# A change to a kernel

A Trainium2 kernel in raw Bass. Each change is traced through the code before it is run; then its result is given, and at the end why.

## The inputs

From the reference program:

~~~python
D_MODEL = 1024
BATCH = 1
SEQ = 256
DEPTH = 2
N_MEM = 256
N_MIXERS = 2
N_CONV_LAYERS = (DEPTH + 1) // 2
N_NSA_LAYERS = DEPTH // 2
CONV_WIDTH = 3
NSA_HEADS = 16
NSA_HEAD_DIM = D_MODEL // NSA_HEADS
NSA_KV_GROUPS = 4
NSA_HPG = NSA_HEADS // NSA_KV_GROUPS
CMP_BLOCK = 32
CMP_STRIDE = 16
CMP_HIDDEN = 2 * NSA_HEAD_DIM
SEL_BLOCK = 64
SEL_TOPK = 16
SEL_FORCE = 1.0e4
WINDOW = 512
Q_BLOCK = 128
XATTN_HEADS = 4
XATTN_HEAD_DIM = 128
XATTN_WIDTH = XATTN_HEADS * XATTN_HEAD_DIM
MIX_WIDTH = D_MODEL + XATTN_WIDTH
CONV_IN_WIDTH = 3 * D_MODEL + XATTN_WIDTH
NSA_IN_WIDTH = (NSA_HEADS * NSA_HEAD_DIM + 6 * NSA_KV_GROUPS * NSA_HEAD_DIM
                + 3 * NSA_HEADS + XATTN_WIDTH)
FFN_HIDDEN = ((8 * D_MODEL + 3 * 256 - 1) // (3 * 256)) * 256
REL_BUCKETS = 32
REL_MAX_DIST = 128
RMS_EPS = 1e-6
NEG = -1e30
kernel_name = "hybrid_shortconv_nsa_interleaved"
_drawn_inputs = setup_inputs
def setup_inputs(seed: int = 0) -> dict:
    key = jax.random.key(seed)
    ks = jax.random.split(key, 24)
    nrm = lambda k, shape, fan_in: jax.random.normal(k, shape, jnp.float32) * (fan_in ** -0.5)
    gain = lambda k, shape: 1.0 + 0.1 * jax.random.normal(k, shape, jnp.float32)
    return {
        "x": jax.random.normal(ks[0], (BATCH, SEQ, D_MODEL), jnp.float32),
        "mem": jax.random.normal(ks[1], (BATCH, N_MEM, D_MODEL), jnp.float32),
        "norm_mix_g": gain(ks[2], (DEPTH, D_MODEL)),
        "norm_mem_g": gain(ks[3], (DEPTH, D_MODEL)),
        "norm_ffn_g": gain(ks[4], (DEPTH, D_MODEL)),
        "norm_final_g": gain(ks[5], (D_MODEL,)),
        "w_in_conv": nrm(ks[6], (N_CONV_LAYERS, D_MODEL, CONV_IN_WIDTH), D_MODEL),
        "conv_w": nrm(ks[7], (N_CONV_LAYERS, CONV_WIDTH, D_MODEL), CONV_WIDTH),
        "w_in_nsa": nrm(ks[8], (N_NSA_LAYERS, D_MODEL, NSA_IN_WIDTH), D_MODEL),
        "cmp_pos_k": 0.1 * jax.random.normal(ks[9], (N_NSA_LAYERS, CMP_BLOCK, NSA_HEAD_DIM), jnp.float32),
        "cmp_w1_k": nrm(ks[10], (N_NSA_LAYERS, CMP_BLOCK * NSA_HEAD_DIM, CMP_HIDDEN), CMP_BLOCK * NSA_HEAD_DIM),
        "cmp_w2_k": nrm(ks[11], (N_NSA_LAYERS, CMP_HIDDEN, NSA_HEAD_DIM), CMP_HIDDEN),
        "cmp_pos_v": 0.1 * jax.random.normal(ks[12], (N_NSA_LAYERS, CMP_BLOCK, NSA_HEAD_DIM), jnp.float32),
        "cmp_w1_v": nrm(ks[13], (N_NSA_LAYERS, CMP_BLOCK * NSA_HEAD_DIM, CMP_HIDDEN), CMP_BLOCK * NSA_HEAD_DIM),
        "cmp_w2_v": nrm(ks[14], (N_NSA_LAYERS, CMP_HIDDEN, NSA_HEAD_DIM), CMP_HIDDEN),
        "rel_bias": 0.5 * jax.random.normal(ks[15], (REL_BUCKETS, NSA_HEADS), jnp.float32),
        "w_mem_kv": nrm(ks[16], (DEPTH, D_MODEL, 2 * XATTN_WIDTH), D_MODEL),
        "w_out": nrm(ks[17], (DEPTH, MIX_WIDTH, D_MODEL), MIX_WIDTH),
        "w_ffn_in": nrm(ks[18], (DEPTH, D_MODEL, 2 * FFN_HIDDEN), D_MODEL),
        "w_ffn_out": nrm(ks[19], (DEPTH, FFN_HIDDEN, D_MODEL), FFN_HIDDEN),
    }
def setup_inputs(seed=0):
    import zlib
    import numpy as np
    out = dict(_drawn_inputs(seed))
    spreads = {}
    factors = {'norm_mem_g': 5.544,
     'cmp_pos_k': 64.0,
     'cmp_pos_v': 3.762,
     'cmp_w1_k': 4.014,
     'cmp_w2_k': 3.787,
     'rel_bias': 2.959}
    for name, (base, spread) in spreads.items():
        noise = np.random.default_rng([zlib.crc32(name.encode()), seed]).standard_normal(out[name].shape)
        drawn = base * np.exp(spread * noise) if base else spread * noise
        out[name] = __import__('jax').numpy.asarray(drawn.astype(out[name].dtype))
    for name, factor in factors.items():
        out[name] = (out[name] * factor).astype(out[name].dtype)
    return out
~~~

## The kernel

This version passes the check below. Parts that the changes do not touch are left out, as marked.

~~~python
from contextlib import ExitStack
import numpy as np
import concourse.bass as bass
from concourse import mybir
ALU = mybir.AluOpType
ACT = mybir.ActivationFunctionType
AX_X = mybir.AxisListType.X
F32 = mybir.dt.float32
F32R = mybir.dt.float32r
P = 128
D, S, M = 1024, 256, 256
KT = D // P
TT = S // P
XH = 4
H, G, HPG, DK = 16, 4, 4, 64
MIXT = (D + XH * P) // P
FT = 2816 // P
# ... lines 18 to 23 left out
AHEAD = 5
# ... lines 25 to 32 left out
PARTS = [("mem_k0", 4), ("mem_v0", 4), ("xq0", 4), ("conv", 3 * KT), ("out0", MIXT), ("ffn0", 3 * FT - 1),
         ("mem_k1", 5), ("mem_v1", 4), ("cmp_k", 2), ("kq0", 3), ("w1_k", 2), ("cmp_v", 2), ("q0", 3), ("w1_v", 2),
         ("gates", 1), ("nat_v", 4), ("kq1", 6), ("xq1", 4), ("out1", MIXT), ("ffn1", 3 * FT)]
START, TOTAL = {}, 0
for _name, _count in PARTS:
    START[_name] = TOTAL
    TOTAL += _count
COUNT = dict(PARTS)
LAST_DOWN = [START["mem_k1"] + 2, START["ffn1"] + 3 * FT - 1]
KEY_CHUNKS = [[START["mem_k0"] + a for a in range(XH)], [START["mem_k1"] + a for a in (0, 1, 3, 4)]]
MEM_UNITS = [("mem", a, t) for a in range(XH) for t in range(TT)]
NSA_UNITS = [[("nsa", g, t, a) for t in range(TT) for a in range(HPG)] for g in range(G)]
UNITS = MEM_UNITS + NSA_UNITS[0] + NSA_UNITS[1] + MEM_UNITS + NSA_UNITS[2] + NSA_UNITS[3]
FIRST_UNIT = [0, len(MEM_UNITS), len(UNITS)]
DRAIN = 5
OUT_ORDER = [list(range(MIXT)), [0, 1, 2, 3, 8, 9, 10, 11, 4, 5, 6, 7]]
def halves(items, starts):
    return [(r + half, item + (half,)) for item, r in zip(items, starts) for half in range(2)]
def by_step(pairs):
# ... lines 52 to 58 stand in the diff
]
def steps_of(layer):
    first, end = FIRST_UNIT[layer], FIRST_UNIT[layer + 1]
    return [(n, BESIDE[layer].get(n - first, [])) for n in range(first, end + DRAIN)]
def is_unit(layer, n):
    return FIRST_UNIT[layer] <= n < FIRST_UNIT[layer + 1]
def makes_output(n):
    return UNITS[n][2] == TT - 1 if UNITS[n][0] == "mem" else UNITS[n][3] == HPG - 1
def outputs_before(n, kind=None):
    return sum(makes_output(m) and kind in (None, UNITS[m][0]) for m in range(n))
def values_through(n):
    return sum(UNITS[m][0] == "nsa" or makes_output(m) for m in range(n + 1))
def keys_of(n):
    return TT if UNITS[n][0] == "mem" else 2 * (UNITS[n][2] + 1)
def build(nc, stream, xT, memT, gains, conv_w, cmp_pos, cmp_w2, rel_bias, dist_fwd, ident, outT):
    table_dram = nc.dram_tensor("bias_by_distance", (H, 2 * S), F32, kind="Internal").ap()
    with ExitStack() as ctx:
# ... lines 76 to 84 left out
        n_hi = sb("n_hi", [P, KT, S], F32R)
        n_lo = sb("n_lo", [P, KT, S], F32R)
# ... lines 87 to 92 left out
        mem_rstd = sb("mem_rstd", [P, M])
        rstd_sq = sb("rstd_sq", [P, S])
        rcol = sb("rcol", [P, 3, TT])
# ... lines 96 to 98 left out
        idt = sb("idt", [P, P])
# ... lines 100 to 103 left out
        bias_c = sb("bias_c", [P, TT, H, NC])
        pos = sb("pos", [P, 2, CS])
        w2 = sb("w2", [P, 2, P])
        xq = sb("xq", [P, XH, S])
        mk = sb("mk", [P, XH, M])
        mv = sb("mv", [P, 2, XH * P])
# ... lines 110 to 116 left out
        v_nat = sb("v_nat", [P, TT, 2, G, DK])
        gate = sb("gate", [P, TT, 3, H])
        c_sb = v_nat[:, 0].rearrange("p b g d -> p b (g d)")
        conv = v_nat[:, 1].rearrange("p b g d -> p b (g d)")
# ... lines 121 to 128 left out
        pcT = sb("pcT", [P, G * TT, P])
        att = sb("att", [P, 3, 2, S])
        probT = sb("probT", [P, 2, 4, P])
        xprobT = sb("xprobT", [P, 2, TT, P])
# ... lines 133 to 146 left out
        small_loaded = sem("small_loaded")
# ... lines 148 to 157 left out
        NORMS = ["mem0", "x0", "f0", "mem1", "x1", "f1", "end"]
# ... lines 159 to 161 left out
        rms_ready = sem("rms_ready")
# ... lines 163 to 168 left out
        rcol_copied = sem("rcol_copied")
        mk_copied = sem("mk_copied")
        tile_copied = sem("tile_copied")
        rows_copied = sem("rows_copied")
# ... lines 173 to 182 left out
        blocks_ready = sem("blocks_ready")
# ... lines 184 to 207 left out
        SUMMED = ["mem0", "x0", "f0", "x1", "f1", "end"]
# ... lines 209 to 213 left out
        def tile_target(part, j):
            if part.startswith("xq"):
                return xq[:, j], XSCALE
            if part == "q0":
                return q_sb[:, 1 + j], SCALE
            pair = int(part[-1])
# ... lines 220 to 253 left out
        def _(pool):
# ... lines 255 to 272 left out
            pool.wait_ge(rstd_ready, len(SUMMED))
# ... lines 274 to 277 left out
        def _(act):
# ... lines 279 to 284 left out
            def split_to(end):
                while split[0] < min(end, TOTAL):
                    c = split[0]
                    split_hi(c, c % RING, 16 * (c // RAW + 1), c >= RING)
                    split[0] += 1
            def split_loop(i, k, count):
                for _ in range(count):
                    c = split[0] + k[0]
                    split_hi(i * RING + c, c % RING, i * (16 * RING // RAW) + 16 * (c // RAW + 1))
                    k[0] += 1
            def copy_rows(part, outs, banks, factor):
                split_to(START[part] + 4 + AHEAD)
                act.wait_ge(chunk_done, START[part] + 4)
                for t, out in enumerate(outs):
                    nc.scalar.mul(out, bank[banks[t]][:], rcol[:, factor, t:t + 1]).then_inc(rows_copied, 1)
            def columns(k, factor):
                act.wait_ge(rcol_ready, k)
                nc.scalar.copy(rcol[:, factor], bank[7][:, 0:TT]).then_inc(rcol_copied, 1)
            def gained(name):
                src, hi = (mem, m_hi) if name.startswith("mem") else (h, n_hi)
                act.wait_ge(gain_loaded, 16)
                for m in range(KT):
                    if name == "mem0":
                        act.wait_ge(mem_loaded[m // (KT // 2)], 16)
                    elif name == "x0":
                        act.wait_ge(x_loaded, 16)
                    elif name != "mem1":
                        act.wait_ge(residual_added, KT // 2 * (SUMMED.index(name) - 2) + m // 2 + 1)
                    nc.scalar.mul(hi[:, m], src[:, m], gain[:, NORMS.index(name), m:m + 1]).then_inc(n_hi_ready, 1)
            def square(name):
                src, k = norm_source(name), SUMMED.index(name)
                for m in range(KT // 2):
                    if name == "mem0":
                        act.wait_ge(mem_loaded[1], 16)
                    elif name == "x0":
                        act.wait_ge(x_loaded, 16)
                    else:
                        act.wait_ge(residual_added, KT // 2 * (k - 2) + m + 1)
                    if m >= 2:
                        act.wait_ge(sq_added, ADDS * k + 1)
                    elif k:
                        act.wait_ge(sq_added, ADDS * (k - 1) + 2 + m)
                    nc.scalar.activation(sq[m % 2][:], src[:, 2 * m:2 * m + 2], ACT.Square).then_inc(sq_ready, 1)
            def root(name):
                k = SUMMED.index(name)
# ... lines 330 to 333 left out
                nc.scalar.activation(rms[:], bank[7][:, 0:S], ACT.Sqrt, bias=eps[:, 0:1],
                                     scale=1.0 / D).then_inc(rms_ready, 1)
# ... lines 336 to 347 left out
            def copy_turned(n):
                u = UNITS[n]
                act.wait_ge(turned, n + 1)
                if u[0] == "mem":
# ... lines 352 to 354 left out
                    out, blocks = xprobT[:, :, u[2]], TT
# ... lines 356 to 368 left out
            def attention(layer):
                chunk = START["out0"] if layer == 0 else START["kq1"]
                for n, beside in steps_of(layer):
                    split_to(chunk + AHEAD)
# ... lines 373 to 378 left out
                    for what, *which in beside:
                        if what == "cmp_scores":
# ... lines 381 to 383 left out
            def ffn(layer):
# ... lines 385 to 392 left out
                square(f"f{layer}")
                split_to(base + 1 + AHEAD)
                root(f"f{layer}")
                split_to(base + 2 + AHEAD)
                gate_silu(0, 0)
                hidden_hi(0, 0)
                split_to(base + 4 + AHEAD)
                gate_silu(1, 1)
                hidden_hi(1, 1)
                if layer == 0:
                    gained("mem1")
                split_to(base + 5 + AHEAD)
                with act.Fori(0, FFN_LOOPS) as i:
                    k = [0]
                    for j in (0, 1):
                        split_loop(i, k, 1)
                        gate_silu(i * 2 + (2 + j), j)
                        split_loop(i, k, 1)
                        hidden_hi(i * 2 + (2 + j), j)
                        split_loop(i, k, 1)
                split[0] += FFN_LOOPS * RING
                for f in (FT - 2, FT - 1):
# ... lines 415 to 420 stand in the diff
            gained("mem0")
            split_to(2)
# ... lines 423 to 435 stand in the diff
            split_to(START["conv"] + AHEAD)
            with act.Fori(0, KT // 2) as i:
                k = [0]
                for j in (0, 1):
                    split_loop(i, k, 2)
                    act.wait_ge(chunk_done, i * RING + (START["conv"] + 3 * j + 2))
                    nc.scalar.copy(c_sb[:, j], bank[j][:, 0:S]).then_inc(c_copied, 1)
                    split_loop(i, k, 1)
                    act.wait_ge(tok_ready, i * 2 + (j + 1))
                    nc.scalar.copy(mix_hi[:, bass.ds(i * 2 + j, 1)], conv[:, j:j + 1]).then_inc(tok_hi, 1)
            split[0] += 3 * KT
            act.wait_ge(table_stored, 16)
            attention(0)
            split_to(START["ffn0"] + AHEAD)
# ... lines 450 to 456 stand in the diff
            columns(2, 1)
            nc.scalar.mul(rcol[:, 2], bank[7][:, 0:TT], -1.0).then_inc(rcol_copied, 1)
            for kv, w1 in enumerate(("w1_k", "w1_v")):
                split_to(START[("cmp_k", "cmp_v")[kv]] + 2 + AHEAD)
                act.wait_ge(blocks_ready, kv + 1)
                nc.scalar.copy(r_hi[:], r_raw[:]).then_inc(blocks_hi, 1)
                split_to(START[w1] + 2 + AHEAD)
                act.wait_ge(chunk_done, START[w1] + 2)
                nc.scalar.activation(hmid[:, kv], bank[4][:, 0:G * NC], ACT.Silu).then_inc(hmid_ready, 1)
            split_to(START["gates"] + 1 + AHEAD)
            act.wait_ge(chunk_done, START["gates"] + 1)
            act.wait_ge(rcol_copied, 3)
            for t in range(TT):
# ... lines 470 to 476 stand in the diff
            square("end")
            for m in range(KT):
                nc.scalar.mul(mem[:, m], h[:, m], gain[:, NORMS.index("end"), m:m + 1]).then_inc(out_gained, 1)
                if m == 3:
                    root("end")
        @block.vector
        def _(dve):
            split = [0]
            steps = [0]
            def link(ins):
                steps[0] += 1
                ins.then_inc(dve_step, 1)
                dve.wait_ge(dve_step, steps[0])
# ... lines 490 to 493 left out
            def split_to(end):
                while split[0] < min(end, TOTAL):
                    split_lo(split[0], split[0] % RING)
                    split[0] += 1
            def split_loop(i, k, count):
                for _ in range(count):
                    c = split[0] + k[0]
                    split_lo(i * RING + c, c % RING)
                    k[0] += 1
# ... lines 503 to 513 left out
            def gained_lo(name, m):
                src, hi, lo = (mem, m_hi, m_lo) if name.startswith("mem") else (h, n_hi, n_lo)
                dve.wait_ge(gain_loaded, 16)
                if name == "x0":
                    dve.wait_ge(x_loaded, 16)
                elif not name.startswith("mem"):
                    dve.wait_ge(residual_added, KT // 2 * (SUMMED.index(name) - 2) + m // 2 + 1)
                dve.wait_ge(n_hi_ready, his[0] + 1)
                nc.vector.scalar_tensor_tensor(out=lo[:, m], in0=src[:, m],
                                               scalar=gain[:, NORMS.index(name), m:m + 1], in1=f32(hi[:, m]),
                                               op0=ALU.mult, op1=ALU.subtract).then_inc(n_lo_ready, 1)
                his[0] += 1
            def add_squares(name):
                k = SUMMED.index(name)
                dve.wait_ge(sq_ready, KT // 2 * k + 2)
                if k:
                    dve.wait_ge(sum_ready, k)
                nc.vector.tensor_tensor(sq_sum[:], sq[0][:], sq[1][:], ALU.add).then_inc(sq_added, 1)
                for m in (2, 3):
                    dve.wait_ge(sq_ready, KT // 2 * k + m + 1)
                    dve.wait_ge(sq_added, ADDS * k + m - 1)
                    nc.vector.tensor_tensor(sq_sum[:], sq_sum[:], sq[m % 2][:], ALU.add).then_inc(sq_added, 1)
                dve.wait_ge(sq_added, ADDS * k + 3)
                nc.vector.tensor_tensor(sq_sum[:, 0], sq_sum[:, 0], sq_sum[:, 1], ALU.add).then_inc(sq_added, 1)
            def inverse(name):
                k = SUMMED.index(name)
                dve.wait_ge(rms_ready, k + 1)
                nc.vector.reciprocal((mem_rstd if name == "mem0" else rstd)[:], rms[:]).then_inc(rstd_ready, 1)
                dve.wait_ge(rstd_ready, k + 1)
            def residual_and_gain(done, name):
                add_residual(done, 0)
                for b in range(4):
                    if b < 3:
                        add_residual(done, b + 1)
                    for m in (2 * b, 2 * b + 1):
                        if name != "end":
                            gained_lo(name, m)
                add_squares(name)
            tiles = [0]
            def copy_tile(c, out, scale):
                dve.wait_ge(chunk_done, c + 1)
# ... lines 555 to 563 stand in the diff
                nc.vector.tensor_tensor(mk[:, 2 * pair:2 * pair + 2], bank[4 + pair][:].rearrange("p (a m) -> p a m", a=2),
                                        mem_rstd[:, None].to_broadcast([P, 2, M]), ALU.mult).then_inc(mk_copied, 1)
            def largest(n):
                u, k, b = UNITS[n], n % 3, bank[4 + n % 2]
                dve.wait_ge(scores_ready, n + 1)
                if u[0] == "mem":
                    if n >= 3:
                        dve.wait_ge(turned, n - 2)
                    nc.vector.reduce_max(col[:, k, 0, 0:1], b[:, 0:M], AX_X, negate=True).then_inc(max_ready, 1)
                    return
                keys, head = (u[2] + 1) * P, u[1] * HPG + u[3]
                dve.wait_ge(turned, n - 2)
                link(nc.vector.tensor_tensor(att[:, k, :, 0:keys], b[:].rearrange("p (b s) -> p b s", b=2)[:, :, 0:keys],
# ... lines 577 to 599 left out
            def compressed(pair):
# ... lines 601 to 605 left out
                lcs = lc[:].rearrange("p (t o a) c -> p t o (a c)", t=TT, o=2)
                biases = bias_c[:, :, heads].rearrange("p t (o a) c -> p t o (a c)", o=2)
                for odd in range(2):
                    ins = nc.vector.tensor_tensor(lcs[:, :, odd], cmp_bank(odd)[:, 0:TT * HPG * NC].rearrange(
                        "p (t x) -> p t x", t=TT), biases[:, :, odd], ALU.add)
# ... lines 611 to 619 left out
                scaled = colc[:, 3].rearrange("p (t h) -> p t h", t=TT)
# ... lines 621 to 623 left out
            def attention(layer):
                chunk = START["out0"] if layer == 0 else START["kq1"]
                for n, beside in steps_of(layer):
# ... lines 627 to 630 left out
                    split_to(chunk + AHEAD)
                    if is_unit(layer, n - 1):
                        scale(n - 1)
                    for what, *which in beside:
                        if what == "tile" and which[-1]:
                            copy_tile(chunk, *tile_target(*which[:-1]))
                        elif what == "cmp_scores":
                            compressed(*which)
                        elif what == "cmp_turn":
# ... lines 640 to 644 left out
            def ffn(layer):
# ... lines 646 to 666 left out
                split_to(base + 1 + AHEAD)
                inverse(name)
                for f in (0, 1):
                    scale_gate_up(f, f, base + 2 + 2 * f)
                    split_to(base + 2 + 2 * f + AHEAD)
# ... lines 672 to 676 left out
                split_to(base + 5 + AHEAD)
                with dve.Fori(0, FFN_LOOPS) as i:
                    k = [0]
                    for j in (0, 1):
                        f = i * 2 + (2 + j)
                        split_loop(i, k, 1)
                        scale_gate_up(f, j, i * RING + (base + 5 + 3 * j + 2))
                        split_loop(i, k, 1)
                        hidden(f, j)
                        split_loop(i, k, 1)
                        hidden_lo(f, j)
                split[0] += FFN_LOOPS * RING
                for f in (FT - 2, FT - 1):
                    scale_gate_up(f, f % 2, base + 3 * f + 1)
# ... lines 691 to 696 stand in the diff
                gained_lo("mem0", m)
            split_to(2)
            add_squares("mem0")
# ... lines 700 to 718 stand in the diff
            with dve.Fori(0, KT // 2) as i:
                k = [0]
                done = [0]
                def chain(ins):
                    done[0] += 1
                    ins.then_inc(dve_step, 1)
                    dve.wait_ge(dve_step, i * per + (conv_steps + done[0]))
                for j in (0, 1):
                    ft = i * 2 + j
                    split_loop(i, k, 2)
                    dve.wait_ge(c_copied, ft + 1)
                    chain(nc.vector.tensor_tensor(vpad[:, j, 2:S + 2], bank[j][:, S:2 * S], c_sb[:, j], ALU.mult))
                    chain(nc.vector.tensor_tensor(vpad[:, j, 2:S + 2], vpad[:, j, 2:S + 2], rstd_sq[:], ALU.mult))
                    chain(nc.vector.tensor_scalar(conv[:, j], vpad[:, j, 0:S], taps[:, 0, bass.ds(ft, 1)], None, ALU.mult))
                    for tap in (1, 2):
                        chain(nc.vector.scalar_tensor_tensor(out=conv[:, j], in0=vpad[:, j, tap:tap + S],
# ... lines 735 to 743 stand in the diff
                    dve.wait_ge(tok_lo, ft + 1)
                assert done[0] == per
            steps[0] += per * (KT // 2)
            split[0] += 3 * KT
            attention(0)
# ... lines 749 to 757 stand in the diff
                    dve.wait_ge(chunk_done, START[part] + pair + 1)
                    link(nc.vector.tensor_tensor(silu[:, pair], bank[2 + pair][:, 0:S], rstd[:], ALU.mult))
                    for gg in range(2):
                        for half in range(2):
                            src = silu[64 * gg:64 * gg + 64, pair, CS * half:CS * (half + NC)]
                            at = slice(64 * half, 64 * half + 64)
                            ins = nc.vector.tensor_tensor(
                                r_raw[at, :, 2 * pair + gg], src.rearrange("p (c l) -> p l c", l=CS),
                                pos[at, kv, :, None].to_broadcast([64, CS, NC]), ALU.add)
                ins.then_inc(blocks_ready, 1)
            def blocks_low(kv):
                dve.wait_ge(blocks_hi, kv + 1)
# ... lines 770 to 786 stand in the diff
            for a in range(HPG):
                nc.vector.tensor_copy(vc[32 * a:32 * a + NC, :, a * DK:(a + 1) * DK],
                                      bank[5][0:NC, 0:G * DK].rearrange("p (g d) -> p g d", g=G))\
                    .then_inc(kvc_copied, 1)
            split_to(START["gates"] + 1 + AHEAD)
            dve.wait_ge(gate_exp, 1)
            link(nc.vector.tensor_scalar(gate[:], gate[:], 1.0, None, ALU.add))
            link(nc.vector.reciprocal(gate[:], gate[:]))
            split_to(START["nat_v"] + COUNT["nat_v"] + AHEAD)
            dve.wait_ge(bias_loaded, 16)
            dve.wait_ge(consts_set, CONSTS)
            for t in range(TT):
                last = (t + 1) * P - CB
# ... lines 800 to 805 left out
            split_to(START["ffn1"] + AHEAD)
            ffn(1)
            inverse("end")
# ... lines 809 to 813 left out
        def _(pe):
# ... lines 815 to 829 left out
            copied = [0]
            def project_tile(c, x_hi, x_lo, normed=None, half=None):
                if copied[0] >= 2:
                    pe.wait_ge(tile_copied, copied[0] - 1)
                project(c, c % RING, bank[copied[0] % 2][:, 0:S], x_hi, x_lo, normed, half)
                copied[0] += half != 0
            def project_tiles(part, x_hi, x_lo, normed=None):
                for n in range(COUNT[part]):
                    project_tile(START[part] + n, x_hi, x_lo, normed if n == 0 else None)
            def project_rows(part, x_hi, x_lo, banks):
                for j in range(4):
                    c = START[part] + j
                    slot = c % RING
                    pe.wait_ge(lo_ready, c + 1)
                    for kt in (2 * j, 2 * j + 1):
                        cols = slice(kt % 2 * 512, kt % 2 * 512 + 512)
                        for t in range(TT):
                            at = slice(t * P, t * P + P)
                            out = bank[banks[t]][:]
                            nc.tensor.matmul(out, x_hi[:, kt, at], w_hi[:, slot, cols], start=kt == 0, stop=False)
                            nc.tensor.matmul(out, x_lo[:, kt, at], w_hi[:, slot, cols], start=False, stop=False)
                            ins = nc.tensor.matmul(out, x_hi[:, kt, at], w_lo[:, slot, cols],
                                                   start=False, stop=kt == KT - 1)
                    ins.then_inc(chunk_done, 1)
            squares = [0]
            def sum_squares():
                k = squares[0]
                pe.wait_ge(sq_added, ADDS * (k + 1))
                if k:
                    pe.wait_ge(rms_ready, k)
                    pe.wait_ge(out_lo, outputs_before(FIRST_UNIT[(k - 1) // 2]))
                nc.tensor.matmul(bank[7][:, 0:S], ones[:], sq_sum[:, 0], start=True, stop=True).then_inc(sum_ready, 1)
                squares[0] += 1
            def accumulate(c, slot, x_hi, x_lo, first, last, half=None):
                pe.wait_ge(lo_ready, c + 1)
                for m in half_of(half):
                    ins = three_passes(bank[m // 2][:, m % 2 * S:m % 2 * S + S], slot, slice(m * P, m * P + P),
                                       x_hi, x_lo, first and m % 2 == 0, last, skip_group_check=True)
# ... lines 868 to 897 left out
            def values(n):
# ... lines 899 to 909 left out
                    return
                g, t, a = u[1:]
                if a == 0:
                    pe.wait_ge(pcT_copied, g // 2 + 1)
                    for half in range(2):
                        nc.tensor.matmul(bank[7][:, half * P:half * P + P], vc[:, g, half * P:half * P + P],
                                         pcT[:, g * TT + t], start=half == 0, stop=False, skip_group_check=True)
                for br in range(2):
                    for kt in range(t + 1):
                        last = a == HPG - 1 and br == 1 and kt == t
                        ins = nc.tensor.matmul(bank[7][DK * (a % 2):DK * (a % 2) + DK, a // 2 * P:a // 2 * P + P],
                                               v_nat[:, kt, br, g], probT[:, n % 2, br * (t + 1) + kt],
                                               start=False, stop=last, skip_group_check=True)
# ... lines 923 to 928 stand in the diff
                    for t in range(TT):
                        for a in range(HPG):
                            at, g = t * HPG + a, 2 * pair + odd
                            ins = nc.tensor.matmul(cmp_bank(odd)[:, at * NC:(at + 1) * NC], query(g, a, t),
                                                   kc[64 * odd:64 * odd + 64, g], start=True, stop=True)
                ins.then_inc(sc_ready, 1)
            def compressed_turn(pair):
                pe.wait_ge(pc_ready, pair + 1)
                for k in range(2 * TT):
                    odd, t = divmod(k, TT)
                    at = (t * 2 + odd) * HPG
                    ins = nc.tensor.transpose(bank[2][:, k * P:k * P + P],
                                              pc[:, at:at + HPG].rearrange("p h c -> p (h c)"), idt[:])
                ins.then_inc(pcT_ready, 1)
            def mix_out(layer, j, half=None):
                c, kt = START[f"out{layer}"] + j, OUT_ORDER[layer][j]
                if j == 0:
                    pe.wait_ge(tile_copied, copied[0])
                    pe.wait_ge(rows_copied, (3 if layer else 1) * TT)
# ... lines 948 to 954 left out
            def attention(layer):
                chunk, outs = (START["out0"] if layer == 0 else START["kq1"]), 0
                for n, beside in steps_of(layer):
# ... lines 958 to 963 left out
                    for what, *which in beside:
                        if what == "tile":
                            project_tile(chunk, n_hi, n_lo, half=which[-1])
# ... lines 967 to 969 left out
                        elif what == "cmp_scores":
# ... lines 971 to 978 left out
            def ffn(layer):
                base = START[f"ffn{layer}"]
                def gate_up(f, parity, c, slot, normed=None):
                    if not (layer == 0 and isinstance(f, int) and f < 2):
                        pe.wait_ge(up_scaled, f + (layer * FT - 1))
                    for j in range(2):
                        project(c + j, (slot + j) % RING, bank[4 + parity][:, j * S:j * S + S], n_hi, n_lo,
                                normed if j == 0 else None)
                def down(f, parity, c, slot, first=False, last=False):
                    pe.wait_ge(hid_lo_ready, f + (layer * FT + 1))
                    accumulate(c, slot % RING, hid_hi[:, parity], hid_lo[:, parity], first, last)
                gate_up(0, 0, base, base, NORMS.index(f"f{layer}"))
                sum_squares()
                gate_up(1, 1, base + 2, base + 2)
                down(0, 0, base + 4, base + 4, first=True)
# ... lines 994 to 998 left out
                for f in (FT - 2, FT - 1):
                    c = base + 3 * f - 1
                    gate_up(f, f % 2, c, c)
                    down(f - 1, (f - 1) % 2, c + 2, c + 2)
                if layer == 0:
                    pe.wait_ge(up_scaled, FT - 1)
                    memory_key(1, 0)
                    memory_key(1, 1)
                down(FT - 1, (FT - 1) % 2, LAST_DOWN[layer], LAST_DOWN[layer], last=True)
                if layer == 0:
                    pe.wait_ge(up_scaled, FT)
            def memory_key(layer, a, normed=None):
                c = KEY_CHUNKS[layer][a]
# ... lines 1012 to 1018 stand in the diff
                ins.then_inc(rcol_ready, 1)
            memory_key(0, 0, NORMS.index("mem0"))
            memory_key(0, 1)
# ... lines 1022 to 1033 stand in the diff
                project(c + 1, (slot + 1) % RING, bank[j][:, S:2 * S], n_hi, n_lo)
                project(c + 2, (slot + 2) % RING, bank[4 + j][:, 0:S], n_hi, n_lo)
            pe.wait_ge(tile_copied, copied[0])
            pe.wait_ge(mk_copied, 2)
            base = START["conv"]
            for j in (0, 1):
                conv_tile(j, base + 3 * j, base + 3 * j)
            with pe.Fori(1, KT // 2) as i:
                for j in (0, 1):
                    pe.wait_ge(tok_ready, i * 2 + (j - 1))
# ... lines 1044 to 1057 stand in the diff
                    project(c, c % RING, bank[2 + pair][:, 0:S], n_hi, n_lo, None if pair else normed)
            def hidden(kv, part):
                pe.wait_ge(blocks_lo, kv + 1)
                for j in range(2):
                    c = START[part] + j
                    pe.wait_ge(lo_ready, c + 1)
                    for l in range(8):
                        ll = 8 * j + l
                        ins = three_passes(bank[4][:, 0:G * NC], c % RING, slice(l * P, l * P + P),
                                           r_hi[:, ll].rearrange("p g c -> p (g c)"),
                                           r_lo[:, ll].rearrange("p g c -> p (g c)"), ll == 0, ll == CS - 1)
                    ins.then_inc(chunk_done, 1)
            raw_blocks("cmp_k", NORMS.index("x1"))
            columns(2, "x1", rstd)
            pe.wait_ge(rows_copied, 2 * TT)
            project_tiles("kq0", n_hi, n_lo)
            pe.wait_ge(mk_copied, 4)
            hidden(0, "w1_k")
            pe.wait_ge(blocks_ready, 1)
# ... lines 1077 to 1079 left out
            project_tiles("q0", n_hi, n_lo)
            hidden(1, "w1_v")
            c = START["gates"]
            pe.wait_ge(lo_ready, c + 1)
            for t in range(TT):
                at, out = slice(t * P, t * P + P), bank[6][:, t * 3 * H:(t + 1) * 3 * H]
                for kt in range(KT):
                    cols = slice(kt * 3 * H, (kt + 1) * 3 * H)
                    nc.tensor.matmul(out, n_hi[:, kt, at], w_hi[:, c % RING, cols], start=kt == 0, stop=False)
                    nc.tensor.matmul(out, n_lo[:, kt, at], w_hi[:, c % RING, cols], start=False, stop=False)
                    ins = nc.tensor.matmul(out, n_hi[:, kt, at], w_lo[:, c % RING, cols], start=False, stop=kt == KT - 1)
            ins.then_inc(chunk_done, 1)
            pe.wait_ge(hmid_ready, 2)
            pe.wait_ge(kvc_copied, 1)
            for g in range(G):
# ... lines 1095 to 1106 stand in the diff
def layout(x):
    def tiles(w):
        k, n = w.shape
        return w.reshape(k // P, P, n // P, P).transpose(2, 1, 0, 3).reshape(n // P, P, k)
    def rows(w):
        return w.reshape(4, 2, P, 512).transpose(0, 2, 1, 3).reshape(4, P, CHUNK)
    def by_input(w):
        return w.reshape(-1, P, CHUNK)
    conv, nsa = x["w_in_conv"][0], x["w_in_nsa"][0]
    kv0 = H * DK
    kvs = [nsa[:, kv0 + i * G * DK:kv0 + (i + 1) * G * DK] for i in range(6)]
    gates = nsa[:, kv0 + 6 * G * DK:kv0 + 6 * G * DK + 3 * H]
    q = nsa[:, :H * DK].reshape(D, G // 2, 2, HPG, DK).transpose(0, 1, 3, 2, 4).reshape(D, H * DK)
# ... lines 1120 to 1132 left out
    parts = {
        "conv": np.stack([c, u, b], 1).reshape(3 * KT, P, CHUNK),
        "xq0": tiles(conv[:, 3 * D:]), "xq1": tiles(nsa[:, -XH * P:]),
        "cmp_k": tiles(kvs[0]), "cmp_v": tiles(kvs[1]),
        "w1_k": w1(x["cmp_w1_k"][0]), "w1_v": w1(x["cmp_w1_v"][0]),
        "nat_v": rows(np.concatenate([kvs[3], kvs[5]], 1)), "gates": gate_chunk,
    }
    for i in range(2):
        parts[f"kq{i}"] = np.concatenate([tiles(kvs[2])[i:i + 1], tiles(kvs[4])[i:i + 1], tiles(q)[4 * i:4 * i + 4]])
        parts[f"mem_k{i}"] = tiles(x["w_mem_kv"][i][:, :XH * P])
        parts[f"mem_v{i}"] = rows(x["w_mem_kv"][i][:, XH * P:])
        parts[f"out{i}"] = by_input(x["w_out"][i])[OUT_ORDER[i]]
        parts[f"ffn{i}"] = ffn(i)
    parts["kq0"], parts["q0"] = parts["kq0"][:3], parts["kq0"][3:]
# ... lines 1147 to 1184 left out
~~~

## The check

Each version is built for the chip and then run in the instruction-level simulator with its race detector on. The run must end, and the outputs must be finite and agree with the reference within bounds. A version can fail by a data race, a semaphore race, a deadlock, NaN or inf, wrong values, a read of memory that it has not written, or a refusal by the build. The simulator fills memory that was never written with NaN and refuses most reads of bytes that still belong to an earlier tile.

## Change 1, to the kernel above

~~~diff
--- before.py
+++ after.py
@@ -52,7 +52,7 @@
     return {r: [item for at, item in pairs if at == r] for r, _ in pairs}
 BESIDE = [
     by_step([(r, ("out", j, half)) for j, r in enumerate([*range(KT), 9, 11, 12]) for half in range(2)]),
-    by_step([(0, ("cmp_scores", 0)), (2, ("cmp_turn", 0)), (13, ("cmp_scores", 1)), (15, ("cmp_turn", 1))]
+    by_step([(1, ("cmp_scores", 0)), (3, ("cmp_turn", 0)), (13, ("cmp_scores", 1)), (15, ("cmp_turn", 1))]
             + halves([("tile", "kq1", j) for j in range(6)], range(0, 12, 2))
             + halves([("tile", "xq1", j) for j in range(XH)], range(12, 20, 2))
             + halves([("out", j) for j in range(10)], [*range(20, 36, 2), 37, 39])),
@@ -415,6 +415,8 @@
                     split_to(base + 3 * f + 1 + AHEAD)
                     gate_silu(f, f % 2)
                     hidden_hi(f, f % 2)
+                if layer == 0:
+                    split_to(LAST_DOWN[0] + 1 + AHEAD)
             act.wait_ge(consts_set, 2)
             nc.scalar.activation(warm[:], eps[:], ACT.Sqrt)
             split_to(1)
@@ -423,13 +425,14 @@
             square("mem0")
             split_to(3)
             gained("x0")
-            square("x0")
             split_to(4)
             root("mem0")
-            split_to(AHEAD)
+            split_to(6)
+            square("x0")
+            split_to(START["mem_v0"] + 3)
+            columns(1, 0)
+            split_to(START["xq0"] + 3)
             root("x0")
-            split_to(START["xq0"] + 1)
-            columns(1, 0)
             act.wait_ge(rcol_copied, 1)
             copy_rows("mem_v0", [mv[:, t] for t in range(2)], (2, 3), 0)
             split_to(START["xq0"] + COUNT["xq0"] + AHEAD)
@@ -450,7 +453,7 @@
             ffn(0)
             gained("x1")
             square("x1")
-            split_to(KEY_CHUNKS[1][2] + 1 + AHEAD)
+            split_to(START["cmp_k"] + AHEAD)
             root("x1")
             copy_rows("mem_v1", [mv[:, t] for t in range(2)], (0, 1), 0)
             split_to(START["cmp_k"] + 2 + AHEAD)
@@ -470,7 +473,7 @@
                 ins = nc.scalar.activation(gate[:, t].rearrange("p b h -> p (b h)"),
                                            bank[6][:, t * 3 * H:(t + 1) * 3 * H], ACT.Exp, scale=rcol[:, 2, t:t + 1])
             ins.then_inc(gate_exp, 1)
-            copy_rows("nat_v", [v_nat[:, t].rearrange("p b g d -> p (b g d)") for t in range(TT)], (0, 1), 1)
+            copy_rows("nat_v", [v_nat[:, t].rearrange("p b g d -> p (b g d)") for t in range(TT)], (2, 3), 1)
             attention(1)
             split_to(START["ffn1"] + AHEAD)
             ffn(1)
@@ -555,9 +558,9 @@
                 nc.vector.scalar_tensor_tensor(out=out, in0=bank[tiles[0] % 2][:, 0:S], scalar=scale, in1=rstd[:],
                                                op0=ALU.mult, op1=ALU.mult).then_inc(tile_copied, 1)
                 tiles[0] += 1
-            def copy_tiles(part):
-                for n in range(COUNT[part]):
-                    split_to(START[part] + n + 1 + AHEAD)
+            def copy_tiles(part, first, end):
+                for n in range(first, end):
+                    split_to(START[part] + n + AHEAD)
                     copy_tile(START[part] + n, *tile_target(part, n))
             def memory_keys(layer, pair):
                 dve.wait_ge(chunk_done, KEY_CHUNKS[layer][2 * pair + 1] + 1)
@@ -691,6 +694,8 @@
                     split_to(base + 3 * f + 1 + AHEAD)
                     hidden(f, f % 2)
                     hidden_lo(f, f % 2)
+                if layer == 0:
+                    split_to(LAST_DOWN[0] + 1 + AHEAD)
                 residual_and_gain(LAST_DOWN[layer] + 1, "x1" if layer == 0 else "end")
             split_to(1)
             for m in range(KT):
@@ -700,19 +705,19 @@
             split_to(3)
             for m in range(KT):
                 gained_lo("x0", m)
-            add_squares("x0")
             split_to(4)
             inverse("mem0")
-            split_to(AHEAD)
+            split_to(6)
+            add_squares("x0")
+            split_to(START["mem_v0"] + 3)
+            memory_keys(0, 0)
+            memory_keys(0, 1)
+            split_to(START["xq0"] + 3)
             inverse("x0")
             link(nc.vector.tensor_tensor(rstd_sq[:], rstd[:], rstd[:], ALU.mult))
-            split_to(START["mem_v0"] + AHEAD)
-            memory_keys(0, 0)
-            memory_keys(0, 1)
-            split_to(START["xq0"] + 1)
             dve.wait_ge(table_ready, 1)
             nc.vector.tensor_copy(tab_row, bank[6][0:H, :]).then_inc(table_copied, 1)
-            copy_tiles("xq0")
+            copy_tiles("xq0", 0, XH)
             split_to(START["conv"] + AHEAD)
             per = 2 * 6
             conv_steps = steps[0]
@@ -735,9 +740,9 @@
                                                              scalar=taps[:, tap, bass.ds(ft, 1)], in1=conv[:, j],
                                                              op0=ALU.mult, op1=ALU.add))
                     chain(nc.vector.tensor_tensor(conv[:, j], conv[:, j], rstd[:], ALU.mult))
-                    split_loop(i, k, 1)
                     dve.wait_ge(chunk_done, i * RING + (START["conv"] + 3 * j + 3))
                     nc.vector.tensor_tensor(conv[:, j], bank[4 + j][:, 0:S], conv[:, j], ALU.mult).then_inc(tok_ready, 1)
+                    split_loop(i, k, 1)
                     dve.wait_ge(tok_hi, ft + 1)
                     nc.vector.tensor_tensor(mix_lo[:, bass.ds(ft, 1)], conv[:, j:j + 1], f32(mix_hi[:, bass.ds(ft, 1)]),
                                             ALU.subtract).then_inc(tok_lo, 1)
@@ -749,9 +754,10 @@
             split_to(START["ffn0"] + AHEAD)
             ffn(0)
             split_to(KEY_CHUNKS[1][2] + 1 + AHEAD)
-            inverse("x1")
             memory_keys(1, 0)
             memory_keys(1, 1)
+            split_to(START["cmp_k"] + AHEAD)
+            inverse("x1")
             split_to(START["cmp_k"] + AHEAD)
             def blocks(kv, part):
                 for pair in range(2):
@@ -770,17 +776,19 @@
                 nc.vector.tensor_tensor(r_lo[:], r_raw[:], f32(r_hi[:]), ALU.subtract).then_inc(blocks_lo, 1)
             split_to(START["cmp_k"] + 2 + AHEAD)
             blocks(0, "cmp_k")
+            copy_tiles("kq0", 0, 1)
             blocks_low(0)
-            copy_tiles("kq0")
+            copy_tiles("kq0", 1, 3)
             split_to(START["cmp_v"] + 2 + AHEAD)
             dve.wait_ge(blocks_lo, 1)
             blocks(1, "cmp_v")
             dve.wait_ge(kvc_ready, 1)
             nc.vector.tensor_copy(kc[:], bank[5][:, 0:G * NC].rearrange("p (g c) -> p g c", g=G))\
                 .then_inc(kvc_copied, 1)
+            copy_tiles("q0", 0, 1)
             dve.wait_ge(chunk_done, START["w1_k"] + 2)
             blocks_low(1)
-            copy_tiles("q0")
+            copy_tiles("q0", 1, 3)
             split_to(START["gates"] + AHEAD)
             dve.wait_ge(consts_set, CONSTS)
             dve.wait_ge(kvc_ready, 2)
@@ -923,6 +931,7 @@
                 ins.then_inc(values_done, 1)
             def compressed_scores(pair):
                 pe.wait_ge(kvc_copied, 1 + HPG)
+                pe.wait_ge(rows_copied, 3 * TT)
                 if pair:
                     pe.wait_ge(pcT_copied, pair)
                 for odd in range(2):
@@ -1012,7 +1021,7 @@
                 project(c, c % RING, bank[4 + a // 2][:, a % 2 * M:a % 2 * M + M], m_hi, m_lo, normed)
             def columns(k, norm, source):
                 pe.wait_ge(rstd_ready, SUMMED.index(norm) + 1)
-                pe.wait_ge(rms_ready, 2 * k)
+                pe.wait_ge(rms_ready, SUMMED.index(norm) + 1)
                 for t in range(TT):
                     ins = nc.tensor.matmul(bank[7][:, t:t + 1], source[:, t * P:t * P + P], idt[:, 0:1],
                                            start=True, stop=True)
@@ -1022,12 +1031,13 @@
             pe.wait_ge(consts_set, CONSTS)
             sum_squares()
             memory_key(0, 2)
-            sum_squares()
             memory_key(0, 3)
             pe.wait_ge(small_loaded, SMALL)
             nc.tensor.matmul(bank[6][0:H, :], tab[:], fwd, start=True, stop=True).then_inc(table_ready, 1)
+            columns(1, "mem0", mem_rstd)
             project_rows("mem_v0", m_hi, m_lo, (2, 3))
-            columns(1, "mem0", mem_rstd)
+            pe.wait_ge(rcol_copied, 1)
+            sum_squares()
             project_tiles("xq0", n_hi, n_lo, normed=NORMS.index("x0"))
             def conv_tile(j, c, slot):
                 project(c, slot % RING, bank[j][:, 0:S], n_hi, n_lo)
@@ -1044,14 +1054,13 @@
                     conv_tile(j, i * RING + (base + 3 * j), base + 3 * j)
             pe.wait_ge(tok_ready, KT)
             pe.wait_ge(table_copied, 1)
-            pe.wait_ge(rcol_copied, 1)
             attention(0)
             ffn(0)
             memory_key(1, 2)
-            sum_squares()
             memory_key(1, 3)
             pe.wait_ge(residual_added, KT)
             project_rows("mem_v1", m_hi, m_lo, (0, 1))
+            sum_squares()
             def raw_blocks(part, normed=None):
                 for pair in range(2):
                     c = START[part] + pair
@@ -1095,12 +1104,10 @@
                 ins = nc.tensor.matmul(bank[5][0:NC, g * DK:(g + 1) * DK], hmid[:, 1, g * NC:(g + 1) * NC],
                                        w2[:, 1, 0:DK], start=True, stop=True)
             ins.then_inc(kvc_ready, 1)
-            pe.wait_ge(tile_copied, copied[0])
-            project_rows("nat_v", n_hi, n_lo, (0, 1))
-            pe.wait_ge(rows_copied, 3 * TT)
+            pe.wait_ge(blocks_ready, 2)
+            project_rows("nat_v", n_hi, n_lo, (2, 3))
             pe.wait_ge(rcol_copied, 3)
             pe.wait_ge(gate_exp, 1)
-            pe.wait_ge(blocks_ready, 2)
             attention(1)
             ffn(1)
             sum_squares()
~~~

### Trace

1. Inventory, in diff order.
 - `BESIDE`: layer 1's first `cmp_scores`/`cmp_turn` move from steps 0/2 to 1/3.
 - ACT: extra `split_to` after layer 0's ffn; `square("x0")`, `columns(1, 0)` and `root("x0")` reordered; split before `root("x1")` grows; nat_v read from banks 2, 3.
 - DVE: `copy_tiles` takes a range and splits one chunk fewer; `add_squares("x0")`, `memory_keys` and the inverses move; the conv split moves after `tok_ready`; kq0/q0 copies are cut in two.
 - PE: `compressed_scores` waits `rows_copied` 3*TT; `columns` waits `rms_ready` by norm index; both x0 and x1 `sum_squares` move later; nat_v uses banks 2, 3 behind `blocks_ready` 2; the waits on `tile_copied`, on `rows_copied` before attention(1) and on `rcol_copied` before attention(0) go or move.

2. Numbers. Two conv tiles per trip use 6 chunks, so RING is 6 and chunk c reuses the slot of c-6. Starts: mem_v0 4, xq0 8, conv 12, out0 36, ffn0 48, mem_k1 113, mem_v1 118, cmp_k 122, kq0 124, w1_k 127, cmp_v 129, q0 131, w1_v 134, gates 136, nat_v 137, kq1 141. The last down of ffn0 is 115.

3. Does the prologue close a cycle? PE does keys 0, 1, mem0's sum, keys 2, 3, the table, then `columns(1, "mem0", mem_rstd)`, which needs rstd_ready 1 and rms_ready 1. ACT reaches `root("mem0")` after chunks 0..3 are split, and DVE's `inverse("mem0")` follows. ACT squares x0: m=0 and 1 need sq_added 2 and 3, already made by mem0; m=2 and 3 need 5, from DVE's first x0 add. That add needs sq_ready 6 and sum_ready 1. No cycle. Splitting to 7 needs chunk 0 done. `columns(1, 0)` needs rcol_ready 1, made before mem_v0. Both engines split to 11: chunk 7 needs chunk 1 done and chunk 10 needs chunk 4. PE's mem_v0 chunk 4 already has its low part, so it runs.

4. Bank 7 in that stretch: mem0's sum is read by root (rms_ready 1), the columns follow, ACT copies them (rcol_copied 1), PE waits for that, then writes x0's sum. `root("x0")` is next on ACT, and the copy of mem_v0 follows with rcol_copied 1 met. What guards bank 7 before attention(0), now that the later wait is gone? PE waits `tile_copied` 4 after xq0; those DVE copies follow `inverse("x0")`, which waits rms_ready 2, an increment made after ACT's read. The skill page on PSUM says that updates attached to an instruction fire on completion. The order holds. mem_rstd is written before rstd_ready 1, and idt is covered by small_loaded.

5. xq0 with the shorter look-ahead: DVE splits to 13, 14, 15, 16. PE tiles 8 and 9 have low parts; tile 10 waits tile_copied 1, tile 11 waits 2. Chunk 15 needs chunk 9 done. All move. conv enters with split at 17.

6. Conv trip 0, j=0: DVE splits 17 and 18 (chunks 11, 12 done), waits chunk_done 14 through c_copied, then 15; chunk 14 was split already. Then it splits 19 (chunk 13 done). j=1 splits 20, 21 and needs chunk_done 18, whose chunk 17 is split. Trip 1's chunk 18 waits tok_ready 1, given. The last trip ends at split 41, equal to 17 + 24. ACT's matching split of 19 asks only chunk_done 14. Closed.

7. End of ffn(0): both engines split from 117 to 121. Chunk 120 needs chunk 114 done, which is `memory_key(1, 1)`. PE issues 113 and 114 after up_scaled 21, before the down of 115; their low parts exist at 117. hid_lo of f=21 precedes the split on DVE, so nothing waits backwards.

8. Layer change: PE does 116, 117, waits residual_added 8, does 118..121, then x1's sum. DVE splits to 122 (chunk 115 done), copies keys at chunk_done 118, and splits to 127 (chunk 120 done). ACT does the same before `root("x1")`. No split up to 127 needs the sum. `columns(2, "x1", rstd)` still waits 4 and 4. Bank 0/1 reads of mem_v1 are closed by `rows_copied, 2 * TT`.

9. kq0: tiles start at index 4. Chunk 126 waits tile_copied 5, which DVE now gives before `blocks_low(0)`. Copy 124 asks chunk_done 125, and PE gets there after the columns. The splits to 130, 131 and 136 need chunks 123, 124 and 129; w1_k 127, 128 have low parts and blocks_lo 1 comes first. q0 index 9 waits tile_copied 8, given by the copy of 131. The lines producing kvc_ready 1 are left out, but the former order also demanded it before any q0 copy.

10. Nat_v in banks 2, 3: the last readers are DVE's cmp_v block reads, which precede blocks_ready 2, waited by PE. With `tile_copied` removed, are the q tiles complete when attention starts? The copy of 133 is issued before DVE splits 138. PE's nat_v chunk 138 waits lo_ready 139. The skill page on TensorE states that DVE's queue is strict FIFO, and the code relies on a last instruction's increment for its predecessors. Closed. A kq1 tile into bank 0 waits tile_copied 9, and the next waits 10.

11. Moving `cmp_scores` also moves `kvc_copied, 1 + HPG` to step 1. Unit 9 there writes bank 5, which the vc copies read. Is it guarded? Step 0 still projects kq1's first half, chunk 141, needing lo_ready 142; DVE splits 141 in `split_to(START["gates"] + 1 + AHEAD)`, after the vc copies. Guarded. Bank 4 is behind hmid_ready 2, bank 6 behind gate_exp, bank 7 behind rcol_copied 3.

12. v_nat: values of an a=0 unit wait pcT_copied 1, which needs `compressed_turn(0)`, which follows `compressed_scores(0)` and its `rows_copied` 6 on PE. ACT writes those rows before attention(1), so this cannot hang.

13. Could PE reach unit 8's values before step 3's `cmp_turn`? The call offsets are left out (958 to 963, 971 to 978). Values before the beside work at step 3 would hang; after it, or at offset 4, they would not. With DRAIN 5 and the chain max, scale at n-1, turn, values, either fits. No printed line shows the bad order. Bank 2/3 for `cmp_bank` is likewise unprinted; the new wait covers its bank reuse.

14. Forecast: every printed count closes. The riskiest new access is unit 9's write to bank 5, closed by lo_ready 142 at step 0; the unprinted placement of the values call remains the doubt. A pass is expected.

Verdict before the run: it passes the check (chance of passing: 75 in 100).

### Result

The version passed the check.

## Why change 1 passed

A near version failed with a data race:

~~~text
RaceCondition: Single-core race (core 0)
READ(idt) without proper synchronization with prior op WRITE(idt) that updates small_loaded to 48, but this READ only waited on small_loaded >= 0. The prior op is SDMA packets on SWDGE queue 0 (qPoolDynamic) engines 0,1,2,3,4,5,6,7,8,9,10,11,12,13,14,15 (#2 on engine 0).
Prior Instruction I-112 :  PL DMACopy out=[dt.float32@idt_set:[[128, 128], [1, 128]]] in=[dt.float32@ident_set:[[128, 128], [1, 128]]] queue=qPoolDynamic mode=Copy oob_is_err=True cce_op=AluOpType.bypass single_packet=False ant_dge_precooked=False  update:S[small_loaded]+=16
[cut]
~~~

From that version to this one (the hunks that bear on the fault; 11 others are left out):

~~~diff
--- before.py
+++ after.py
@@ -1027,9 +1033,10 @@
             memory_key(0, 2)
             memory_key(0, 3)
-            sum_squares()
-            columns(1, "mem0", mem_rstd)
             pe.wait_ge(small_loaded, SMALL)
             nc.tensor.matmul(bank[6][0:H, :], tab[:], fwd, start=True, stop=True).then_inc(table_ready, 1)
+            columns(1, "mem0", mem_rstd)
             project_rows("mem_v0", m_hi, m_lo, (2, 3))
+            pe.wait_ge(rcol_copied, 1)
+            sum_squares()
             project_tiles("xq0", n_hi, n_lo, normed=NORMS.index("x0"))
             def conv_tile(j, c, slot):
~~~

The place most easily broken is the first read of `idt`. `columns(1, "mem0", mem_rstd)` multiplies by `idt[:, 0:1]`, and `idt` is filled by a DMA that raises `small_loaded`. In the near version PE ran `sum_squares()` and then `columns(1, "mem0", mem_rstd)` above `pe.wait_ge(small_loaded, SMALL)`. Its waits on `rstd_ready`, `rms_ready` and `consts_set` say nothing about that DMA. The message names the pair: a READ of `idt` against DMACopy I-112, which takes `small_loaded` to 48, with the reader having waited only for `>= 0`.

Here the call stands below `pe.wait_ge(small_loaded, SMALL)` and the table matmul, so the same read is ordered. The value of `SMALL` is not printed; the clean run shows it suffices. The kernel before the change was protected the same way, since its `columns` call followed that wait and `project_rows("mem_v0", ...)`.

The move also puts the columns in bank 7 between two sums. `rms_ready` 1 closes mem0's read, and `pe.wait_ge(rcol_copied, 1)` before `sum_squares()` closes ACT's copy of the columns. The deciding rule, that a reader must be synchronized with the DMA that fills its operand, here by PE's wait on `small_loaded`, comes from the message. The Trainium skill's DMA page agrees that only the full increment means the data landed.

On a chip. No chip run of this version is shown, and a pass in the simulator leaves that open.

The trace in hindsight. The real risk was closed in step 4, in one clause: "idt is covered by small_loaded". It is right, but it quotes no line and does not say that the call had moved close behind that wait; `SMALL` is left out. Step 14 ranks unit 9's write to bank 5 as riskiest, while the near version broke at the `idt` read. Steps 9, 11 and 13 lean on left-out lines: the source of `kvc_ready` 1, the order of work inside a step, and the place of the values call. The pass settles for the simulator that no cycle or race arises there. The recounted values hold: splits 41, 117, 121, 122 and 127, `tile_copied` 5, 8 and 9, and `lo_ready` 142.

To carry over. When a call moves earlier on an engine's queue, list every operand it reads, constants loaded by DMA included, and find for each the wait that still stands above it. Then check the reused PSUM bank on both sides of the call's new place.
